# Rescheduling the last layer's output-projection tail: product order, early operand loads and residual fetches

A Trainium2 kernel in Tile, reviewed for correctness before it was run.

## The reference

~~~python
import jax, jax.numpy as jnp
from jax import lax
import numpy as np
D_MODEL = 2048
BATCH = 1
SEQ = 256
DEPTH = 2
HEAD_DIM = 128
ROPE_THETA = 10000.0
BLOCK_Q = 128
EPS = 1e-6
NEG_INF = -1e30
A_HEADS = 8
A_KV_HEADS = 2
IDX_HEADS = 16
IDX_DIM = 128
IDX_TOPK = 256
CONV_CH = 1024
CONV_WIDTH = 31
C_HEADS = 8
N_BRANCH = 3
A_WIDTH = A_HEADS * HEAD_DIM
A_KV_WIDTH = A_KV_HEADS * HEAD_DIM
C_WIDTH = C_HEADS * HEAD_DIM
SPLITS = (A_WIDTH, A_KV_WIDTH, A_KV_WIDTH, A_WIDTH,
          IDX_HEADS * IDX_DIM, IDX_DIM, IDX_HEADS,
          2 * CONV_CH, CONV_CH,
          C_WIDTH, C_WIDTH, C_WIDTH, C_WIDTH,
          N_BRANCH * D_MODEL)
IN_WIDTH = sum(SPLITS)
kernel_name = "hybrid_dsa_conformer_stickbreak_block"
def rms_norm(x, w):
    xf = x.astype(jnp.float32)
    y = xf * lax.rsqrt(jnp.mean(xf * xf, axis=-1, keepdims=True) + EPS)
    return (y * w.astype(jnp.float32)).astype(x.dtype)
def layer_norm(x, w, b):
    xf = x.astype(jnp.float32)
    mu = jnp.mean(xf, axis=-1, keepdims=True)
    var = jnp.mean(jnp.square(xf - mu), axis=-1, keepdims=True)
    y = (xf - mu) * lax.rsqrt(var + EPS)
    return (y * w.astype(jnp.float32) + b.astype(jnp.float32)).astype(x.dtype)
def rope_tables(seq, dim):
    inv = 1.0 / (ROPE_THETA ** (jnp.arange(0, dim, 2, dtype=jnp.float32) / dim))
    ang = jnp.arange(seq, dtype=jnp.float32)[:, None] * inv[None, :]
    return jnp.cos(ang), jnp.sin(ang)
def apply_rope(x, cos, sin):
    half = x.shape[-1] // 2
    xf = x.astype(jnp.float32)
    x1, x2 = xf[..., :half], xf[..., half:]
    c, s = cos[None, :, None, :], sin[None, :, None, :]
    return jnp.concatenate([x1 * c - x2 * s, x2 * c + x1 * s], axis=-1).astype(x.dtype)
def split_points():
    return [int(o) for o in np.cumsum(np.array(SPLITS))[:-1]]
def dsa_attention(q, k, v, qi, ki, wi, top_k):
    b, s, h, dh = q.shape
    g = h // A_KV_HEADS
    gather = jax.vmap(lambda arr, ids: arr[ids])
    outs = []
    for start in range(0, s, BLOCK_Q):
        end = start + BLOCK_Q
        tq = start + jnp.arange(BLOCK_Q)
        causal = jnp.arange(end)[None, :] <= tq[:, None]
        rel = jnp.einsum('bthd,bsd->bhts', qi[:, start:end].astype(jnp.float32), ki[:, :end].astype(jnp.float32))
        score = jnp.einsum('bhts,bth->bts', jax.nn.relu(rel), wi[:, start:end].astype(jnp.float32))
        score = jnp.where(causal[None], score, NEG_INF)
        kk = min(top_k, end)
        _, idx = lax.top_k(score, kk)
        valid = idx <= tq[None, :, None]
        ks = gather(k, idx)
        vs = gather(v, idx)
        qb = q[:, start:end].reshape(b, BLOCK_Q, A_KV_HEADS, g, dh)
        logits = jnp.einsum('btcgd,btncd->btcgn', qb.astype(jnp.float32), ks.astype(jnp.float32)) * (dh ** -0.5)
        logits = jnp.where(valid[:, :, None, None, :], logits, NEG_INF)
        p = jax.nn.softmax(logits, axis=-1)
        o = jnp.einsum('btcgn,btncd->btcgd', p.astype(v.dtype), vs)
        outs.append(o.reshape(b, BLOCK_Q, h * dh))
    return jnp.concatenate(outs, axis=1)
def stick_breaking_attention(q, k, v):
    b, s, h, dh = q.shape
    outs = []
    for start in range(0, s, BLOCK_Q):
        end = start + BLOCK_Q
        tq = start + jnp.arange(BLOCK_Q)
        strict = (jnp.arange(end)[None, :] < tq[:, None])[None, None]
        z = jnp.einsum('bthd,bshd->bhts', q[:, start:end].astype(jnp.float32), k[:, :end].astype(jnp.float32)) * (dh ** -0.5)
        log_beta = jax.nn.log_sigmoid(z)
        log_keep = jnp.where(strict, jax.nn.log_sigmoid(-z), 0.0)
        after = lax.cumsum(log_keep, axis=3, reverse=True) - log_keep
        a = jnp.where(strict, jnp.exp(log_beta + after), 0.0)
        o = jnp.einsum('bhts,bshd->bthd', a.astype(v.dtype), v[:, :end])
        outs.append(o.reshape(b, BLOCK_Q, h * dh))
    return jnp.concatenate(outs, axis=1)
def conformer_conv(u, conv_w, conv_b, ln_w, ln_b):
    a, gt = jnp.split(u, 2, axis=-1)
    y = a * jax.nn.sigmoid(gt)
    y = lax.conv_general_dilated(y, conv_w.astype(y.dtype), window_strides=(1,),
                                 padding=[(CONV_WIDTH - 1, 0)],
                                 dimension_numbers=('NWC', 'WIO', 'NWC'),
                                 feature_group_count=CONV_CH) + conv_b
    y = layer_norm(y, ln_w, ln_b)
    return jax.nn.silu(y)
def hybrid_layer(x, norm_w, w_in, conv_w, conv_b, cln_w, cln_b, w_a_out, w_b_out, w_c_out, w_out, cos, sin, top_k):
    b, s, _ = x.shape
    h = rms_norm(x, norm_w)
    proj = h @ w_in
    (qa, ka, va, za, qi, ki, wi, ub, zb, qc, kc, vc, zc, gates) = jnp.split(proj, split_points(), axis=-1)
    qa = apply_rope(qa.reshape(b, s, A_HEADS, HEAD_DIM), cos, sin)
    ka = apply_rope(ka.reshape(b, s, A_KV_HEADS, HEAD_DIM), cos, sin)
    va = va.reshape(b, s, A_KV_HEADS, HEAD_DIM)
    qi = apply_rope(qi.reshape(b, s, IDX_HEADS, IDX_DIM), cos, sin)
    ki = apply_rope(ki.reshape(b, s, 1, IDX_DIM), cos, sin)[:, :, 0]
    wi = wi * (IDX_HEADS ** -0.5) * (IDX_DIM ** -0.5)
    y_a = (dsa_attention(qa, ka, va, qi, ki, wi, top_k) * jax.nn.silu(za)) @ w_a_out
    y_b = (conformer_conv(ub, conv_w, conv_b, cln_w, cln_b) * jax.nn.silu(zb)) @ w_b_out
    qc = qc.reshape(b, s, C_HEADS, HEAD_DIM)
    kc = kc.reshape(b, s, C_HEADS, HEAD_DIM)
    vc = vc.reshape(b, s, C_HEADS, HEAD_DIM)
    y_c = (stick_breaking_attention(qc, kc, vc) * jax.nn.silu(zc)) @ w_c_out
    g = jax.nn.sigmoid(gates).reshape(b, s, N_BRANCH, D_MODEL)
    merged = g[:, :, 0] * y_a + g[:, :, 1] * y_b + g[:, :, 2] * y_c
    return x + merged @ w_out
def setup_inputs(seed: int = 0) -> dict:
    key = jax.random.key(seed)
    ks = jax.random.split(key, 14)
    f32 = jnp.float32
    nrm = lambda k, shape, scale: jax.random.normal(k, shape, f32) * scale
    return {
        "x": nrm(ks[0], (BATCH, SEQ, D_MODEL), 1.0),
        "norm_w": 1.0 + nrm(ks[1], (DEPTH, D_MODEL), 0.02),
        "w_in": nrm(ks[2], (DEPTH, D_MODEL, IN_WIDTH), D_MODEL ** -0.5),
        "conv_w": nrm(ks[3], (DEPTH, CONV_WIDTH, 1, CONV_CH), CONV_WIDTH ** -0.5),
        "conv_b": nrm(ks[4], (DEPTH, CONV_CH), 0.01),
        "conv_ln_w": 1.0 + nrm(ks[5], (DEPTH, CONV_CH), 0.02),
        "conv_ln_b": nrm(ks[6], (DEPTH, CONV_CH), 0.01),
        "w_a_out": nrm(ks[7], (DEPTH, A_WIDTH, D_MODEL), A_WIDTH ** -0.5),
        "w_b_out": nrm(ks[8], (DEPTH, CONV_CH, D_MODEL), CONV_CH ** -0.5),
        "w_c_out": nrm(ks[9], (DEPTH, C_WIDTH, D_MODEL), C_WIDTH ** -0.5),
        "w_out": nrm(ks[10], (DEPTH, D_MODEL, D_MODEL), (2.0 * D_MODEL) ** -0.5),
        "final_norm_w": 1.0 + nrm(ks[11], (D_MODEL,), 0.02),
    }
def reference(x, norm_w, w_in, conv_w, conv_b, conv_ln_w, conv_ln_b, w_a_out, w_b_out, w_c_out, w_out, final_norm_w):
    seq = x.shape[1]
    top_k = min(IDX_TOPK, seq // 4)
    cos, sin = rope_tables(seq, HEAD_DIM)
    for i in range(DEPTH):
        x = hybrid_layer(x, norm_w[i], w_in[i], conv_w[i], conv_b[i], conv_ln_w[i], conv_ln_b[i],
                         w_a_out[i], w_b_out[i], w_c_out[i], w_out[i], cos, sin, top_k)
    return rms_norm(x, final_norm_w)
_drawn_inputs = setup_inputs
def setup_inputs(seed=0):
    import zlib
    import numpy as np
    out = dict(_drawn_inputs(seed))
    spreads = {}
    factors = {'norm_w': 4.499, 'conv_b': 8.0, 'conv_ln_w': 8.0, 'conv_ln_b': 8.0, 'final_norm_w': 2.91}
    for name, (base, spread) in spreads.items():
        noise = np.random.default_rng([zlib.crc32(name.encode()), seed]).standard_normal(out[name].shape)
        drawn = base * np.exp(spread * noise) if base else spread * noise
        out[name] = __import__('jax').numpy.asarray(drawn.astype(out[name].dtype))
    for name, factor in factors.items():
        out[name] = (out[name] * factor).astype(out[name].dtype)
    return out
~~~

## The kernel before

This version passed the check below.

Parts that the change does not touch are left out, as marked.

~~~python
from contextlib import ExitStack, contextmanager, nullcontext
from functools import partial
import concourse.bass as bass
import concourse.tile as tile
from concourse import mybir
from concourse._compat import with_exitstack
F32 = mybir.dt.float32
F32R = mybir.dt.float32r
AF = mybir.ActivationFunctionType
ALU = mybir.AluOpType
AX = mybir.AxisListType
P = 128
S = 256
NT = S // P
D = 2048
KD = D // P
CW = 1024
KC = CW // P
DEPTH = 2
NH = 8
NIH = 16
TOPK = 64
TAPS = 31
PRE = 2
RAWS = 5
PARTS = 2
LOADS = 5
LATER = 10
URGENT = 10 ** 6
PAD = TAPS - 1
EPS = 1e-6
NEG = -1e30
TAKEN = -3e38
SCALE = float(128 ** -0.5)
WI_SCALE = float(16 ** -0.5 * 128 ** -0.5)
O_QA, O_KA, O_VA, O_ZA = 0, 1024, 1280, 1536
O_QI, O_KI, O_WI = 2560, 4608, 4736
O_UA, O_UG, O_ZB = 4752, 5776, 6800
O_QC, O_KC, O_VC, O_ZC, O_G = 7824, 8848, 9872, 10896, 11920
P_CW, P_CB, P_LW, P_LB, P_END = 0, 248, 256, 264, 272
C_NW, C_ID, C_ONE, C_CB, C_SM, C_UP, C_COS, C_SIN, C_PR = (
    0, 32, 160, 288, 544, 672, 800, 1056, 1312)
C_END = C_PR + DEPTH * P_END
W_IN = ([((c, 512),) for c in (O_QA, O_QA + 512, O_ZA, O_ZA + 512)] +
# ... lines 45 to 47 left out
W_OUT = [((c, 512),) for c in range(0, D, 512)]
# ... lines 49 to 72 left out
def trunk(ctx: ExitStack, tc: tile.TileContext, x, w_in, xt, w_a, w_b, w_c, w_out,
# ... lines 74 to 78 left out
    cp = ctx.enter_context(tc.tile_pool(name="consts", bufs=1))
    wp = ctx.enter_context(tc.tile_pool(name="weights", bufs=1))
    sp = ctx.enter_context(tc.tile_pool(name="slots", bufs=1))
    tp = ctx.enter_context(tc.tile_pool(name="temps", bufs=1))
    dp = ctx.enter_context(tc.tile_pool(name="scratch", bufs=1, space=bass.MemoryType.DRAM))
    ap = ctx.enter_context(tc.tile_pool(name="acc", bufs=2, space=bass.MemoryType.PSUM))
    mp = ctx.enter_context(tc.tile_pool(name="mm", bufs=2, space=bass.MemoryType.PSUM))
    cst = cp.tile([P, C_END], F32, name="cst")
    xin = x.rearrange("(t p) d -> p t d", p=P)
    first = [None]
    fixed = [False]
    def issue_after(ins):
        return nullcontext() if fixed[0] else tc.issue_after(ins)
    def queued():
        return issue_after(first[0].ins) if first[0] is not None else nullcontext()
    x0n = cp.tile([P, C_ID + S], F32, name="x0n")
    idle = tp.tile([P, P], F32, tag="dg", bufs=1, name="idle")
    nc.vector.memset(idle, 0.0)
    eps = cp.tile([P, 1], F32, name="eps")
# ... lines 98 to 101 left out
    ar = cp.tile([P, 2048], F32, name="ar")
# ... lines 103 to 105 left out
    upper_r, ones_r = (cp.tile([P, P], F32R, name=n) for n in ("upper_r", "ones_r"))
# ... lines 107 to 115 left out
    def slot(dt=F32):
        return sp.tile([P, KC, S], dt, tag="s8", bufs=13, name=nm("s8"))
# ... lines 118 to 139 left out
    def mm_tile():
        return mp.tile([P, 1024], F32, tag="mm", name=nm("mm"))
    def acc_tile():
        return ap.tile([P, 512], F32, tag="acc", bufs=4, name=nm("acc"))
    def t4():
        return tp.tile([P, 1024], F32, tag="t4", bufs=4, name=nm("t4"))
    def ev():
        return tp.tile([P, 512], F32, tag="ev", bufs=3, name=nm("ev"))
    def small(w=16, bufs=8):
        return tp.tile([P, w], F32, tag=f"sm{w}", bufs=bufs, name=nm("sm"))
# ... lines 150 to 189 left out
    def drain(after):
# ... lines 191 to 193 left out
        if pace[0][calls[0]] == "0":
            return
        while waiting and waiting[0][0] <= 0:
            with issue_after(after.ins):
                for f in waiting.pop(0)[1]:
# ... lines 199 to 209 left out
    def load_unit(w, k0, kn, segs, dst=None):
        n = sum(c for _, c in segs)
        raw = wp.tile([P, kn, n], F32, tag="raw", bufs=RAWS, name=nm("raw"))
        if dst is None:
            dst = (wp.tile([P, kn, n], F32R, tag=t, bufs=3, name=nm(t)) for t in ("wh", "wl"))
# ... lines 215 to 265 left out
    def away(srcs, tmp, soon=False):
# ... lines 267 to 269 left out
        z = dp.tile([n, 4, 32, 4, k * 32], F32, tag=f"z{k}", bufs=4, name=nm("z"))
# ... lines 271 to 280 left out
    def turned(srcs, use, later=LATER, tmp=None, soon=False):
        n = len(srcs)
        if tmp is None:
            tmp = tp.tile([P, n * 512], F32, tag="zt", bufs=1, name=nm("zt"))
        c = srcs[0].shape[1]
        z = away([v.rearrange("p (k e) -> p k e", e=P) for v in srcs], tmp[:, :n * c], soon)
        def rest():
            y = tp.tile([P, n * 512], F32, tag="zy", bufs=1, name=nm("zy"))
# ... lines 289 to 295 left out
    def blocks(v):
        return v.rearrange("p k (u i) -> p k u i", i=32)
    def chunk_F(w, c0, act, nk, use, later=LATER):
        turned(chunk_N(w, [(c0, 512)], act, nk), use, later)
    def total(acc, dst):
# ... lines 301 to 326 left out
    def token_products(accs, n, w_, act, k0, ku, nk, ts, first_k=0):
        for i, j in ((0, 0), (1, 0), (0, 1)):
            for t, acc in zip(ts, accs):
                for k in range(ku):
                    a = part(act, i, k0 + k, 1, slice(t * P, (t + 1) * P))[:, 0, :]
                    mm = mult(acc[:, :n], a, w_[j][:, k, :], k0 + k == first_k and i == 0 and j == 0,
                              k0 + k == nk - 1 and j == 1)
        return mm
    def token_accs():
# ... lines 336 to 350 left out
    def pieces(n):
        v = tp.tile([P, 512], F32R, tag="ev", bufs=3, name=nm("ev"))
# ... lines 353 to 363 left out
    def va_pair():
        v = sp.tile([P, 2, NT, 2 * P], F32R, tag="va", bufs=1, name=nm("va"))
        return [v[:, i] for i in range(2)]
    ring, spare = [0], [0]
    def raw_unit(w, k0, c0, n=512):
        ring[0] += 1
        if ring[0] % (RAWS + 1) or ring[0] < spare[0]:
            raw = wp.tile([P, 2, 512], F32, tag="raw", bufs=RAWS, name=nm("raw"))
        else:
            raw = sp.tile([P, 2, 512], F32, tag="va", bufs=1, name=nm("va"))
        last_raw[0] = nc.sync.dma_start(raw[:, :, :n], source(w, k0, 2, c0, n))
        return raw
    def plain(w, k0, c0, act, banks, start, stop, nk=2):
        st = Step(lambda: raw_unit(w, k0, c0), None)
        def mm(w_):
            for i, j in ((0, 0), (1, 0), (0, 1)):
                for t, bank in enumerate(banks()):
                    for k in range(2):
                        a = part(act, i, k0 + k, 1, slice(t * P, (t + 1) * P))[:, 0, :]
                        m = mult(bank, a, w_[j][:, k, :], start and i + j + k == 0, stop and j == 1 and k == 1)
            return m
        st.mm = mm
        return st
    def once(make):
        kept = []
        def get():
            if not kept:
                kept.append(make())
            return kept[0]
# ... lines 393 to 399 left out
    class Seven:
        def __init__(self, w, cols, act, sums, lead=7, own=None, adds=False, room=None, wide=False, copy_at=0):
            self.banks = banks = {}
            self.steps = {}
            def bank(n):
                if n not in banks:
                    if wide:
                        banks.update(zip("XY" if n in "XY" else "ZW", wide_accs()))
# ... lines 408 to 413 left out
            area = [ar[:, h * 1024:(h + 1) * 1024].rearrange("p (k c) -> p k c", k=2) for h in range(2)]
            homes = area if own is None and room is None else {}
            third = {}
            def after_raw():
                return issue_after(last_raw[0].ins) if last_raw[0] is not None else nullcontext()
            def two(h):
                if own is not None or room is not None:
                    homes[h] = (own() if room is None else room[0]())[:, h * 1024:(h + 1) * 1024].rearrange("p (k c) -> p k c", k=2)
                with after_raw():
                    nc.sync.dma_start(homes[h], block(0, 1, h))
            def three(h):
                g = ("ph", "pl")[h]
                if room is not None:
                    third[h] = room[1]()[:, h * 1024:(h + 1) * 1024].rearrange("p (k c) -> p k c", k=2)
                elif own is not None:
                    third[h] = area[h]
                else:
                    third[h] = tp.tile([P, 1024], F32, tag=g, bufs=1, name=nm(g)).rearrange("p (k c) -> p k c", k=2)
                with after_raw():
                    nc.sync.dma_start(third[h], block(1, 1, h))
            def first_adds(h):
                nc.gpsimd.dma_start(third[h], block(0, 1, h), accum_op=ALU.add)
            def first_sums(h):
                if own is not None:
                    with in_turn():
                        raw = self.steps["M1", h].raw
                        nc.vector.tensor_add(raw, raw, homes[h])
                    return
                with in_turn():
                    if adds in (1, 2, 4):
                        nc.vector.tensor_add(homes[h], homes[h], self.steps["M1", h].raw)
                        return
                    nc.vector.tensor_add(third[h], third[h], homes[h])
                    nc.vector.tensor_add(homes[h], homes[h], self.steps["M1", h].raw)
            def second_sum(h):
                if own is not None:
                    if adds:
                        nc.gpsimd.dma_start(homes[h], block(1, 1, h), accum_op=ALU.add)
                    with in_turn():
                        if not adds:
                            nc.vector.tensor_add(homes[h], homes[h], third[h])
                        nc.vector.tensor_add(third[h], third[h], self.steps["M1", h].raw)
                    return
                with in_turn():
                    nc.vector.tensor_add(homes[h], third[h], homes[h] if adds == 4 else self.steps["M1", h].raw)
                if adds == 4:
                    first_adds(h)
            def last_sum(h):
                if adds > 1:
                    nc.gpsimd.dma_start((homes if own is None else third)[h], block(1, 0, h), accum_op=ALU.add)
                    return
                if own is not None:
                    with in_turn():
                        nc.vector.tensor_add(third[h], third[h], self.steps["M2", h].raw)
# ... lines 468 to 470 left out
            def product(name, a, k0, t, to, start, load, late=False):
                for h in range(2):
                    def mm(w_, h=h):
                        for i, j in ((0, 0), (1, 0), (0, 1)):
                            for k in range(2):
                                m = mult(bank(to), part(a, i, k0 + h * 2 + k, 1, slice(t * P, (t + 1) * P))[:, 0, :],
                                         w_[j][:, k, :], start and h + i + j + k == 0, False)
                        return m
                    self.steps[name, h] = Step(partial(load, h), mm, 0.5, late)
            def unit_of(k, n):
                return lambda h: raw_unit(w, k * 4 + h * 2, cols[n])
            product("M1", act, 0, 0, "X", True, unit_of(0, 0))
            product("M5", sums, 4, 1, "W", True, lambda h: homes[h] if own is None else self.steps["M1", h].raw, True)
            product("M6", sums, 0, 0, "Y", False, lambda h: (homes if own is None else third)[h], True)
            product("M2", act, 4, 0, "X", False, unit_of(1, 0))
            product("M7", sums, 0, 1, "Y", False, lambda h: (third if own is None else homes)[h], True)
            product("M3", sums, 4, 0, "Z", False, unit_of(1, 1))
            product("M4", act, 4, 1, "Y", False, lambda h: (homes if own is None else third)[h], True)
            st = self.steps
            for h in range(2):
                if lead:
                    st["M5", h].at(-PARTS - lead, partial(two, h), True)
                    st["M5", h].at(-PARTS - (lead + 1 if own is None else 3), partial(three, h), True)
                st["M1", h].at(-PARTS + (own is not None) - 3 * (lead > 12), partial(first_sums, h), True)
                if adds in (1, 2) and own is None:
                    st["M5", h].at(-PARTS - lead + 2, partial(first_adds, h), True)
                st["M5", h].at(-PARTS + 1, partial(second_sum, h), True)
                if lead > 10:
                    st["M6", h].at(-PARTS + 1, partial(last_sum, h), True)
                else:
                    st["M2", h].at(-PARTS + 2, partial(last_sum, h), True)
            self.two, self.three = two, three
            held = once(ev)
            def copied(n, get):
                with tc.high_priority(offset=URGENT):
                    nc.scalar.copy(get(), bank(n))
            st["M1", 1].at(copy_at, partial(copied, "X", lambda: bank("Y")))
            st["M5", 1].at(0, partial(copied, "W", held))
            def fork(n):
                with tc.high_priority(offset=URGENT):
                    nc.vector.tensor_sub(bank(n), held(), bank("Y"))
            st["M6", 1].at(0, partial(fork, "Z"))
            st["M7", 1].at(0, partial(fork, "W"))
        def __getitem__(self, key):
            return self.steps[key]
    def gather(spec, **named):
        lists = {n: list(v) for n, v in named.items() if isinstance(v, list)}
        out = []
        for word in spec.split():
# ... lines 520 to 523 left out
            else:
                g, p = n.split(".")
                out += [named[g][p, h] for h in range(2)] if len(p) == 2 else [named[g][p[:2], "ab".index(p[2])]]
        assert not any(lists.values()), {n: len(v) for n, v in lists.items()}
        return out
    def run(steps, extra=()):
        n = len(steps)
        events = {}
        for i, st in enumerate(steps):
            for off, early, f in st.events:
                events.setdefault((max(i + off, -PARTS), early), []).append(f)
        steps = [*steps, *extra]
        got = 0
        for s in range(-PARTS, n):
            while got < len(steps) and got <= s + PARTS + LOADS:
                if not steps[got].late:
                    steps[got].raw = steps[got].load()
                got += 1
            for f in events.pop((s, True), ()):
                f()
            if s + PARTS < len(steps):
                st = steps[s + PARTS]
                if st.raw is None:
                    st.raw = st.load()
                st.parts = (st.raw, *(wp.tile([P, 2, 512], F32R, tag=t, bufs=3, name=nm(t))[:, :, :st.raw.shape[-1]] for t in ("wh", "wl")))
                high(st.parts)
                low(st.parts, st.cost == 1)
            if s < 0:
                continue
# ... lines 553 to 557 left out
        for key in sorted(events):
            for f in events[key]:
                f()
        return [st.parts for st in steps[n:]]
    def rsqrt_mean(ssum, n, buf=None):
        w_ = ssum.shape[-1]
# ... lines 564 to 588 left out
    def pair(n):
        return tuple(tp.tile([P, n], F32R, tag=t, bufs=1, name=nm(t)) for t in ("ph", "pl"))
# ... lines 591 to 621 left out
    def gate_use(k, o, b, done, y, alone=True):
        sg = t4().rearrange("p (u k i) -> p u k i", k=4, i=32)
        nc.scalar.activation(sg, y, AF.Silu if alone else AF.Sigmoid)
        yield 1
        while (done() if done is not None else False):
            advance(stages[0])
        if not alone:
            nc.vector.tensor_mul(sg, y, sg)
        nc.vector.tensor_mul(y, sg, blocks(o[:, k:k + 4, :]).rearrange("p k u i -> p u k i"))
        split(blocks(hi(b, k, 4)), blocks(lo(b, k, 4)), by_feature(y))
    def gate(c0, o, b, w, hx, done=None, attended=None):
        for k in range(0, KC, 4):
            chunk_F(w, c0 + k * P, hx, KD, partial(gate_use, k, o, b, (lambda k=k: done.count(k // 4) < NT) if done is not None else None, alone=done is attended),
                    LATER + 2 if k else LATER - 1)
    def products_of(yT, pr, j, q, dst, bias=False):
        for c in range(j * 4, j * 4 + 4):
# ... lines 638 to 641 left out
    def tap(yT, cv, pr, c, q):
        wq = pr[:, P_CW + c * TAPS + q:P_CW + c * TAPS + q + 1]
        o = cv[:, c, :]
        nc.vector.scalar_tensor_tensor(o, yT[:, c, q:q + S], wq, o, op0=ALU.mult, op1=ALU.add)
    def x_squares(xc, ssq, q, ts, offset=URGENT):
        n = xc[0].shape[-1]
        sq = ev()
        with tc.high_priority(offset=offset):
            for xt, t in zip(xc, ts):
                nc.scalar.activation(sq[:, :n], xt, AF.Square, accum_out=ssq[:, t, q:q + 1])
    def x_parts_F(xn, k, nw, y):
# ... lines 653 to 662 left out
    x1 = dp.tile([NT, P, D], F32, name="x1")
# ... lines 664 to 673 left out
    for layer in range(DEPTH):
# ... lines 675 to 681 left out
        rb = tp.tile([P, S], F32, tag="rb", bufs=1, name=nm("rb"))
# ... lines 683 to 890 left out
        yT = sp.tile([P, KC, S + PAD], F32, tag="yT", bufs=1, name=nm("yT"))
# ... lines 892 to 898 left out
        def wide():
            return tp.tile([P, 1024], F32, tag="zt", bufs=1, name=nm("zt")).rearrange("p (t f) -> p t f", t=NT)
# ... lines 901 to 964 left out
        wi2 = tp.tile([P, NIH // 2], F32, tag="wi2", bufs=1, name=nm("wi2"))
# ... lines 966 to 1218 left out
        def stick(h0, stuck=stuck, qcT=qcT, kcT=kcT, vcr=vcr, diag=diag):
# ... lines 1220 to 1277 left out
            for q in range(4):
                for n, (i, j) in enumerate(((0, 0), (0, 1), (1, 0))):
                    nc.tensor.matmul(po[:, q * S:(q + 1) * S], vp[i][:, q * P:(q + 1) * P],
                                     wp_[j][:, q * S:(q + 1) * S], start=q % 2 == 0 and n == 0, stop=False,
                                     skip_group_check=True)
            for q in range(4):
# ... lines 1284 to 1295 left out
        ring[0], spare[0] = 0, 10 ** 9
        run(gather("q*8 y*3 g.M1a y g.M5a g.M1b y g.M5b g.M6a y g.M6b g.M2a y g.M2b g.M7a g.M7b y g.M4a c g.M4b c*3 g.M3a d g.M3b d*3 z*8 v*8",
                   g=kg, q=qs, y=za, c=kc_, d=kd_, z=zb, v=vs))
        while len(attended) < 2 * NT:
# ... lines 1300 to 1310 left out
        def conv_norm(cv=cv, pr=pr):
            yT = sp.tile([P, KC, S + PAD], F32, tag="yT", bufs=1, name=nm("yT")).rearrange("p k t -> p (k t)")
            red = yT[:, :4 * S]
            def folded(a, b):
                with issue_after(newest_parts[1].ins):
                    nc.vector.tensor_add(red, a, b)
                yield 1
# ... lines 1318 to 1351 left out
        mgs = Lazy(2, lambda: slot().rearrange("p a b -> p (a b)").rearrange("p (j t d) -> p j t d", j=2, t=NT))
        def mg(j, t, mgs=mgs):
            return mgs[j // 2][:, j % 2, t, :]
        mx = Lazy(KD // 4, lambda: parts(4)[0])
        mf = Lazy(1, slot)
        def use_m(j, y, mx=mx, mf=mf):
            split(blocks(hi(mx, j * 4, 4)), blocks(lo(mx, j * 4, 4)), by_feature(y))
            if j < 2:
                nc.scalar.copy(blocks(mf[0][:, j * 4:j * 4 + 4, :]), by_feature(y))
# ... lines 1361 to 1371 left out
        for j in range(2):
            g = chunk_N(w, [(O_G + j * 512, 512)], hx, KD)
            with tc.high_priority():
                gated(g, [mg(j, t) for t in range(NT)])
            if j == 0:
                settle()
        gc = parts(KC)
        last = layer == DEPTH - 1
        warm_sqrt()
        if last:
            ssq = small(8).rearrange("p (t j) -> p t j", t=NT)
            xfr = Lazy(NT, lambda: slot().rearrange("p a b -> p (a b)"))
# ... lines 1384 to 1387 left out
        nwn = cst[:, C_NW + (DEPTH - 1) * KD:C_NW + DEPTH * KD]
        def residual(c0, n):
            xc = t4()[:, :NT * n].rearrange("p (t d) -> p t d", t=NT)
            if layer == 0:
                nc.sync.dma_start(xc, xin[:, :, c0:c0 + n])
            else:
                nc.sync.dma_start(xc, x1[:, :, c0:c0 + n].rearrange("t p d -> p t d"))
            return xc
        def emit_x(xc, accs, q, c0, ts):
            n = xc.shape[-1]
            with tc.high_priority(offset=URGENT):
                if getattr(accs, "whole", None) is not None:
                    nc.vector.tensor_add(xc, accs.whole, xc)
                else:
                    for a_, t in zip(accs, ts):
                        nc.vector.tensor_add(xc[:, t, :], a_, xc[:, t, :])
            if last:
                sq = ev()
                for t in ts:
                    with tc.high_priority(offset=URGENT):
                        nc.scalar.activation(sq[:, :n], xc[:, t, :], AF.Square, accum_out=ssq[:, t, q:q + 1])
                    nc.vector.tensor_mul(xfr[t][:, c0:c0 + n], xc[:, t, :], fwl[0][:, c0:c0 + n])
            else:
                x_squares([xc[:, t, :] for t in ts], ssq, q, ts)
                turned([xc[:, t, :] for t in ts], partial(x_parts_F, xn, c0 // P, nwn), LATER - (2, 2, 4, 5)[q],
                       t4() if q % 2 else None)
        def store_x(xc, c0):
            if not last:
                n = xc.shape[-1]
                nc.scalar.dma_start(x1[:, :, c0:c0 + n].rearrange("t p d -> p t d"), xc)
        gb = Lazy(KC // 4, lambda: parts(4)[0])
        wc, wb, wo = w_c[layer], w_b[layer], w_out[layer]
        held = {}
        def keep_gate(b, j, g):
            if b:
                held[b, j] = sg = t4().rearrange("p (t d) -> p t d", t=NT)
                gated(g, [sg[:, t, :] for t in range(NT)])
            else:
                gated(g, [mg(j, t) for t in range(NT)])
        def merged(b, j, y):
            sg = held.pop((b, j), None)
            with in_turn() if b == 1 else nullcontext():
                merge(b, j, y, sg)
            if b == 1:
                with in_turn():
                    turned([mg(j, t) for t in range(NT)], partial(use_m, j), LATER - 2 * last - 3 * (not last and j in (1, 3)), soon=True)
        kept_x = {}
        def output(q, banks, k0):
            if last and q == 3:
                return []
            def finished():
                xc = kept_x.pop(q)
                emit_x(xc, banks(), q, q * 512, list(range(NT)))
                store_x(xc, q * 512)
            def ask():
                kept_x[q] = residual(q * 512, 512)
            banks = once(banks or wide_accs)
            steps = [plain(wo, k, q * 512, mx, banks, k == 0, k == KD - 2) for k in range(k0, KD, 2)]
            steps[-1].at(1, finished).at(-4, ask)
            return steps
        def gates(b, j, lead=7, own=None, adds=False):
            c0 = O_G + b * D + j * 512
            g = Seven(w, (c0, c0 + 512), hx, sums, lead, own, adds)
            rest = [[plain(w, k0, c0 + i * 512, hx, lambda i=i: [g.bank(v) for v in ("XY", "ZW")[i]], False, k0 == KD - 2)
                     for k0 in range(KC, KD, 2)] for i in range(2)]
            for i in range(2):
                rest[i][-1].at(1, lambda i=i: keep_gate(b, j + i, [g.bank(v) for v in ("XY", "ZW")[i]]))
            return g, rest[0], rest[1]
        def products(b, wy, j, gx):
            return chunk_steps(wy, j * 512, gx, KC, partial(merged, b, j), wide_accs)
        def gate_steps(c0, o, b, done):
            out = []
            for k in range(0, KC, 4):
                def use(y, k=k):
                    return gate_use(k, o, b, lambda: done.count(k // 4) < NT, y, alone=False)
                out += chunk_steps(w, c0 + k * P, hx, KD, lambda a, use=use, k=k: turned(a, use, LATER + 2 if k else LATER - 1),
                                   None)
            return out
        def norm():
            flush()
            start(conv_norm())
        p0 = 0 if last else 2
        osums = Lazy(2, lambda: parts(4)[0])
        def output_sums(*ks):
            with tc.high_priority():
                differences([mf[0][:, i * 4 + ks[0]:i * 4 + ks[0] + 2, :] for i in range(2)], osums, ks)
        g0, c0, d0 = gates(0, 2, 6, once(lambda: slot().rearrange("p a b -> p (a b)")), 2)
        g2, c2, d2 = gates(2, 0, 6, None, 2)
# ... lines 1476 to 1478 left out
        y0, y2, y1 = ([products(b, wy, j, gx) for j in range(4)] for b, wy, gx in ((0, w_a[layer], ga), (2, wc, gc), (1, wb, gb)))
        zg = Seven(w, (O_ZB, O_ZB + 512), hx, sums, 7, None, 2)
        apart = [once(wide_accs) for _ in range(2)]
        zc, zd = ([plain(w, k0, O_ZB + i * 512, hx, apart[i], k0 == KC, k0 == KD - 2) for k0 in range(KC, KD, 2)]
                  for i in range(2))
        def gate_summed(i):
            vs = [ev() for _ in range(NT)]
            for t, (v, n) in enumerate(zip(vs, ("XY", "ZW")[i])):
                with tc.high_priority():
                    nc.scalar.copy(v, apart[i]()[t])
                with in_turn():
                    nc.vector.tensor_add(v, zg.bank(n), v)
            turned(vs, partial(gate_use, i * 4, cv, gb, lambda: bool(stages), alone=False), LATER if i else LATER - 1)
        zg["M4", 1].at(1, partial(gate_summed, 0))
        zg["M3", 1].at(1, partial(gate_summed, 1))
        for i, st in enumerate((y1[2][3], f1[0]) if not last else (f1[2], f1[3])):
            st.at(0, partial(output_sums, i * 2, i * 2 + 1))
        if last:
            zd[3].at(0, lambda: nc.sync.dma_start(fwl[0], fnw.partition_broadcast(P)))
        if last:
            places = [once(lambda: slot().rearrange("p a b -> p (a b)")) for _ in range(2)]
            o = Seven(wo, (0, 512), mx, osums, 13, None, 4, places)
            n = Seven(wo, (1024, 1536), mx, osums, 11, None, 4, None, True)
            qs = {q: output(q, lambda g=g, v=v: [g.bank(i) for i in v], KC)
                  for q, g, v in ((0, o, "XY"), (1, o, "ZW"), (2, n, "XY"), (3, n, "ZW"))}
        else:
            c, d = 2 - p0, 3 - p0
            places = [once(lambda: slot().rearrange("p a b -> p (a b)")) for _ in range(2)]
            o = Seven(wo, (p0 * 512, p0 * 512 + 512), mx, osums, 10, None, 4, places, True)
            n = Seven(wo, (c * 512, d * 512), mx, osums, 9, None, 4, None, False, 5)
            qs = {q: output(q, lambda g=g, v=v: [g.bank(i) for i in v], KC)
                  for q, g, v in ((c, n, "XY"), (d, n, "ZW"), (p0, o, "XY"), (p0 + 1, o, "ZW"))}
        begin = "g.M1a y g.M5a g.M1b y g.M5b y g.M6a y g.M6b y g.M2a y g.M2b y g.M7a y g.M7b "
        rest = "g.M3a c g.M3b c g.M4a d g.M4b c c d*3"
        z2 = gate_steps(O_ZC, qcT, gc, stuck)
        y0, y2, y1 = (sum(v, []) for v in (y0, y2, y1))
        steps = z2
        z2_end = len(steps)
        thin = begin.replace("M6a y", "M6a").replace("M7a y", "M7a")
        steps += gather(begin + "g.M3a c g.M3b c d c g.M4a d g.M4b c d*2", g=g0, y=y0[:8], c=c0, d=d0)
        steady = len(steps) + 4
        steps += gather(thin + rest, y=y0[8:14], g=g2, c=c2, d=d2)
        at_norm = len(steps) + 16
        steps += gather(thin + rest, g=h2, y=y0[14:] + y2[:4], c=e2, d=f2)
        steps += gather("y g.M1a y g.M5a g.M1b y g.M5b y g.M6a y g.M6b y g.M2a c g.M2b c g.M7a c g.M7b c g.M4a d g.M4b d g.M3a d g.M3b d",
                        g=zg, y=y2[4:10], c=zc, d=zd)
        steps += gather(thin + rest, y=y2[10:], g=g1, c=c1, d=d1)
        if last:
            steps += gather("y*2 " + begin.replace("M6a y", "M6a").replace("M2a y", "M2a") + rest, g=h1, y=y1[:8], c=e1, d=f1)
        else:
            steps += gather("y*2 " + begin.replace("M6a y", "M6a").replace("M2a y", "M2a") +
                            "g.M3a c g.M3b c g.M4a c g.M4b c y*4", g=h1, y=y1[:12], c=e1)
        def no_products():
            with in_turn():
                for f in halves:
                    f()
            pace[0] = "0"
        steps[z2_end + 14].at(0, lambda: pace.__setitem__(0, "z"), True)
        steps[12].at(0, no_products, True)
        steps[12].at(0, lambda: urgent.__setitem__(0, True), True)
        steps[steady - 1].at(0, lambda: urgent.__setitem__(0, False))
        steps[at_norm].at(0, norm)
        c, d = 2 - p0, 3 - p0
        if last:
            steps += gather("o.M1a y o.M1b y*2 o.M5a y o.M5b y o.M6a y o.M6b y*2 o.M7a o.M7b o.M2a o.M2b o.M3a o.M3b "
                            "o.M4a e o.M4b e n.M1a f n.M1b f n.M5a e n.M5b e n.M6a f n.M6b f "
                            "n.M7a n.M7b n.M2a n.M2b n.M3a c n.M3b c n.M4a c n.M4b c",
                            n=n, o=o, y=y1[8:], c=qs[2], e=qs[0], f=qs[1])
        else:
            second = ("n.M1a h n.M1b h*3 y n.M5a y n.M5b y n.M6a n.M6b y n.M2a n.M2b n.M7a n.M7b "
                       "o.M1a c o.M1b d o.M5a c o.M5b d o.M6a n.M4a o.M6b n.M4b c*2 o.M2a d o.M2b o.M7a o.M7b n.M3a n.M3b d "
                       "o.M3a e o.M3b e o.M4a e o.M4b e f*4")
            steps += gather(second, n=n, o=o, y=y1[12:], h=f1, c=qs[c], d=qs[d], e=qs[p0], f=qs[p0 + 1])
        extra = []
        if not last:
            extra = [plain(w_in[layer + 1], k0, O_UG, None, None, False, False) for k0 in range(0, 2 * PRE, 2)]
        order = ExitStack()
        pass
        pass
        ring[0], spare[0] = 0, 4 * RAWS
        early_parts = run(steps, extra)
        fixed[0] = False
        order.close()
        if not last:
            continue
        known, half = small(2), small(2)
        with tc.high_priority(offset=URGENT):
            nc.vector.reduce_sum(known, ssq[:, :, :3], axis=AX.X)
            nc.vector.tensor_scalar(half, known, -0.5 / D, -0.5 * EPS, op0=ALU.mult, op1=ALU.add)
            nc.vector.tensor_scalar(known, known, 1.0 / D, EPS, op0=ALU.mult, op1=ALU.add)
        c0, width = 1536, 512
        xc = residual(c0, width)
        head = [n.bank("Z"), n.bank("W")]
        accs = [head[0], acc_tile()]
        nc.vector.tensor_add(xc[:, 1, :], head[1], xc[:, 1, :])
        oh, ol = ([slot(F32R).rearrange("p (k a) t -> p k (a t)", a=2) for _ in range(2)] for _ in range(2))
        for k0 in range(0, KC, 2):
            ks = slice(k0 % 4, k0 % 4 + 2)
            unit(w_out[layer], KC + k0, 2, [(c0, width)], dst=(oh[k0 // 4][:, ks, :], ol[k0 // 4][:, ks, :]))
        for t in range(NT):
            m, r, b = (small(1) for _ in range(3))
            kn, hf, ss = known[:, t:t + 1], half[:, t:t + 1], ssq[:, t, 3:4]
            if t < NT - 1:
                for h in range(2):
                    token_products([accs[t]], width, (oh[h], ol[h]), mx, KC + h * 4, 4, KD, [t])
                emit_x(xc, [accs[t]], 3, c0, [t])
            else:
                token_products([accs[t]], width, (oh[0], ol[0]), mx, KC, 4, KD, [t], KC)
                token_products([accs[t]], width, (oh[1], ol[1]), mx, KC + 4, 2, KD - 2, [t], KC)
                with tc.high_priority(offset=URGENT):
                    nc.vector.tensor_add(xc[:, t, :], accs[t], xc[:, t, :])
                sa, kn, hf = (small(1) for _ in range(3))
                sq = ev()
                for j, (pt, s_) in enumerate(((acc_tile(), sa), (acc_tile(), ss))):
                    js = slice(j * 256, (j + 1) * 256)
                    for q, (i, v) in enumerate(((0, oh), (1, oh), (0, ol))):
                        for k in range(2):
                            mult(pt[:, :256], part(mx, i, KD - 2 + k, 1, slice(t * P, (t + 1) * P))[:, 0, :],
                                 v[1][:, 2 + k, js], q == 0 and k == 0, q == 2 and k == 1)
                    with tc.high_priority(offset=URGENT):
                        nc.vector.tensor_add(xc[:, t, js], pt[:, :256], xc[:, t, js])
                        nc.scalar.activation(sq[:, js], xc[:, t, js], AF.Square, accum_out=s_)
                        if j == 0:
                            nc.vector.tensor_mul(xfr[t][:, c0:c0 + 256], xc[:, t, js], fwl[0][:, c0:c0 + 256])
                with tc.high_priority(offset=URGENT):
                    nc.vector.tensor_scalar(kn, sa, 1.0 / D, known[:, t:t + 1], op0=ALU.mult, op1=ALU.add)
                    nc.vector.tensor_scalar(hf, sa, -0.5 / D, half[:, t:t + 1], op0=ALU.mult, op1=ALU.add)
                    nc.vector.tensor_mul(xfr[t][:, c0 + 256:D], xc[:, t, js], fwl[0][:, c0 + 256:D])
            with tc.high_priority(offset=URGENT):
                nc.scalar.activation(r, ss, AF.Sqrt, scale=1.0 / D, bias=kn)
# ... lines 1609 to 1636 left out
def kernel(x, norm_w, w_in, conv_w, conv_b, conv_ln_w, conv_ln_b, w_a_out, w_b_out, w_c_out, w_out,
# ... lines 1638 to 1644 left out
    params = np.concatenate([cw, col(conv_b, KC), col(conv_ln_w, KC), col(conv_ln_b, KC)],
                            axis=2)
    ins = {
        "x": np.asarray(x).reshape(S, D), "w_in": in_units(w_in, W_IN),
        "xt": np.concatenate([col(norm_w, KD).reshape(P, -1),
# ... lines 1650 to 1656 left out
    for name, a in ins.items():
        a = np.ascontiguousarray(a)
        arrays[f"in_{name}_dram"] = a
        args.append(nc.dram_tensor(f"in_{name}_dram", a.shape, mybir.dt.from_np(a.dtype), kind="ExternalInput").ap())
    args.append(nc.dram_tensor("out_0_dram", (S, D), F32, kind="ExternalOutput").ap())
# ... lines 1662 to 1666 left out
~~~

## The change

The change retunes the end of the last layer, where two seven-product blocks (`o` and `n`) compute the output projection beside the last branch-1 products. Block `o` now runs its products without an `e` step between them. The plain steps `e` and `f` are spread through block `n`, whose fixed operands are fetched much earlier (lead 18 instead of 11). Residual columns are requested two steps sooner and queued behind the newest weight load, so that they do not delay the weight stream. The first layer's schedule is meant to stay as it was.

~~~diff
--- before.py
+++ after.py
@@ -490,9 +490,9 @@
             for h in range(2):
                 if lead:
                     st["M5", h].at(-PARTS - lead, partial(two, h), True)
                     st["M5", h].at(-PARTS - (lead + 1 if own is None else 3), partial(three, h), True)
-                st["M1", h].at(-PARTS + (own is not None) - 3 * (lead > 12), partial(first_sums, h), True)
+                st["M1", h].at(-PARTS + (own is not None) - 3 * (lead == 13), partial(first_sums, h), True)
                 if adds in (1, 2) and own is None:
                     st["M5", h].at(-PARTS - lead + 2, partial(first_adds, h), True)
                 st["M5", h].at(-PARTS + 1, partial(second_sum, h), True)
                 if lead > 10:
@@ -1429,9 +1429,9 @@
             with in_turn() if b == 1 else nullcontext():
                 merge(b, j, y, sg)
             if b == 1:
                 with in_turn():
-                    turned([mg(j, t) for t in range(NT)], partial(use_m, j), LATER - 2 * last - 3 * (not last and j in (1, 3)), soon=True)
+                    turned([mg(j, t) for t in range(NT)], partial(use_m, j), LATER - (2 if last else 3 * (j in (1, 3))), soon=True)
         kept_x = {}
         def output(q, banks, k0):
             if last and q == 3:
                 return []
@@ -1439,12 +1439,13 @@
                 xc = kept_x.pop(q)
                 emit_x(xc, banks(), q, q * 512, list(range(NT)))
                 store_x(xc, q * 512)
             def ask():
-                kept_x[q] = residual(q * 512, 512)
+                with issue_after(last_raw[0].ins) if last else nullcontext():
+                    kept_x[q] = residual(q * 512, 512)
             banks = once(banks or wide_accs)
             steps = [plain(wo, k, q * 512, mx, banks, k == 0, k == KD - 2) for k in range(k0, KD, 2)]
-            steps[-1].at(1, finished).at(-4, ask)
+            steps[-1].at(1, finished).at(-6 if last else -4, ask)
             return steps
         def gates(b, j, lead=7, own=None, adds=False):
             c0 = O_G + b * D + j * 512
             g = Seven(w, (c0, c0 + 512), hx, sums, lead, own, adds)
@@ -1497,9 +1498,9 @@
             zd[3].at(0, lambda: nc.sync.dma_start(fwl[0], fnw.partition_broadcast(P)))
         if last:
             places = [once(lambda: slot().rearrange("p a b -> p (a b)")) for _ in range(2)]
             o = Seven(wo, (0, 512), mx, osums, 13, None, 4, places)
-            n = Seven(wo, (1024, 1536), mx, osums, 11, None, 4, None, True)
+            n = Seven(wo, (1024, 1536), mx, osums, 18, None, 4, None, True)
             qs = {q: output(q, lambda g=g, v=v: [g.bank(i) for i in v], KC)
                   for q, g, v in ((0, o, "XY"), (1, o, "ZW"), (2, n, "XY"), (3, n, "ZW"))}
         else:
             c, d = 2 - p0, 3 - p0
@@ -1539,11 +1540,11 @@
         steps[steady - 1].at(0, lambda: urgent.__setitem__(0, False))
         steps[at_norm].at(0, norm)
         c, d = 2 - p0, 3 - p0
         if last:
-            steps += gather("o.M1a y o.M1b y*2 o.M5a y o.M5b y o.M6a y o.M6b y*2 o.M7a o.M7b o.M2a o.M2b o.M3a o.M3b "
-                            "o.M4a e o.M4b e n.M1a f n.M1b f n.M5a e n.M5b e n.M6a f n.M6b f "
-                            "n.M7a n.M7b n.M2a n.M2b n.M3a c n.M3b c n.M4a c n.M4b c",
+            steps += gather("o.M1a y o.M1b y*2 o.M5a y o.M5b y o.M6a y o.M6b y o.M7a y o.M7b o.M2a o.M2b o.M3a o.M3b o.M4a o.M4b "
+                            "e n.M1a e n.M1b f*2 n.M5a n.M5b e n.M6a e n.M6b f n.M7a n.M7b f n.M2a n.M2b "
+                            "n.M3a c n.M3b c n.M4a c n.M4b c",
                             n=n, o=o, y=y1[8:], c=qs[2], e=qs[0], f=qs[1])
         else:
             second = ("n.M1a h n.M1b h*3 y n.M5a y n.M5b y n.M6a n.M6b y n.M2a n.M2b n.M7a n.M7b "
                        "o.M1a c o.M1b d o.M5a c o.M5b d o.M6a n.M4a o.M6b n.M4b c*2 o.M2a d o.M2b o.M7a o.M7b n.M3a n.M3b d "
@@ -1566,9 +1567,10 @@
             nc.vector.reduce_sum(known, ssq[:, :, :3], axis=AX.X)
             nc.vector.tensor_scalar(half, known, -0.5 / D, -0.5 * EPS, op0=ALU.mult, op1=ALU.add)
             nc.vector.tensor_scalar(known, known, 1.0 / D, EPS, op0=ALU.mult, op1=ALU.add)
         c0, width = 1536, 512
-        xc = residual(c0, width)
+        with issue_after(last_raw[0].ins):
+            xc = residual(c0, width)
         head = [n.bank("Z"), n.bank("W")]
         accs = [head[0], acc_tile()]
         nc.vector.tensor_add(xc[:, 1, :], head[1], xc[:, 1, :])
         oh, ol = ([slot(F32R).rearrange("p (k a) t -> p k (a t)", a=2) for _ in range(2)] for _ in range(2))
~~~

## The check

The check is the build for the chip, then a run in the instruction-level simulator with its race detector on. The run must end, and the outputs must be finite and agree with the reference within bounds. The ways it can end:

A. it passes
B. a data race: two accesses to the same memory (SBUF, PSUM or DRAM) that nothing orders, a PSUM bank conflict among them
C. a semaphore race: a wait that different increments can meet, or an increment or clear that is not ordered with a wait and can change what the wait sees
D. deadlock or hang: instructions wait on each other for ever, whether the build finds the cycle, the simulator stops, or the run times out
E. NaN or inf turns up in an output or on the way
F. wrong values: finite, but they differ from the reference by more than the check allows
G. a read of memory that was never written or still holds another tile's data, or an access out of bounds
H. the build refuses the kernel: no space, an operand or instruction that the hardware rules do not allow, or a check of the builder such as low-precision accumulation
I. the chip stops the program with an error

## The review, before the run

Positions below count from the start of the last `gather`. Step i is split into parts at s = i-2 and multiplied at s = i.

**Step accounting.** The new string uses eight `y` (`y1[8:]` has 16-8 = 8). It uses four each of `e`, `f` and `c` (k from 8 to 14 by 2) and fourteen halves each of `o` and `n`. That makes 48 steps, so the `assert not any(lists.values())` holds.

**`ar` and `ph`/`pl`, reused by `n` (riskiest).** With lead 18, `n.M5a` at 28 and `n.M5b` at 29 put `three` at 7 and 8 and `two` at 8 and 9.
- The previous owner is `h1`. Its string ends `g.M4a d g.M4b c c d*3`, so `h1.M4b` is at -6 and its last read of `homes` is at s = -8. `h1.M7b` at -13 last reads `third` at s = -15.
- `o` takes its operands from `places`, so it touches neither area.
- The new loads therefore follow the last old reader in code order by at least 15 steps. The tracked dependencies order the rest.

**In-place operand chain of `n`.**
- `first_sums` runs at 21 and 23. The `M1` raws are loaded by then, since loads run to s+7.
- M5 reads `homes` at 26 and 27; `second_sum` rewrites it at 27 and 28.
- M6 reads it at 29 and 31; `last_sum` accumulates at 30 and 32; M4 reads at 42 and 44.
- `third` gets `first_adds` at 27 and 28; M7 reads it at 33 and 34.
- Every read precedes its overwrite.

**Chain of `o`.** M1, M5 and M6 keep their positions. M7 now reads `third` at 11 and 13, after the accumulates at 4 and 6. M4 reads `homes` at 18 and 19, after 8 and 10.

**`lead == 13`.** `o` keeps the -3 shift, and `n` with lead 18 keeps shift 0 as before. A hidden block with another lead above 12 would only form its first sum three steps later, still before M5 reads it.

**PSUM.**
- For `o`, X is copied to Y at 2, Z is forked at 11 and W at 15. M3 starts at 18, M4 at 20, `e` at 22 and `f` at 26.
- For `n`, the copy is at 25, W is saved at 29, and the forks are at 33 and 36. M2 starts at 38, M3 at 40, `c` at 41 and M4 at 44.
- No addition reaches Y before both forks, nor Z or W before its own.
- Accumulating onto engine-written Y, Z and W needs written bits already set, as the Trainium skill's "PSUM — Partial Sum Buffer" states. Pool use and bank-wide 512-column products are unchanged.

**`mx` written before use (least trusted, since the lines that count the delay down are left out).**
- `y1`'s third chunk ends at 6, and `e` first reads `mx[2]` at 22 (21 before).
- Its fourth chunk now ends at 14 instead of 13, with `mx[3]` first read at 30 instead of 29.
- With cost 0.5 for block halves, steps 16–29 total 9. The old steps 15–28 also total 9, against `later` = 8. The raw step count also matches, so the proven margin is kept.
- `LATER - (2 if last else 3 * (j in (1, 3)))` equals the old expression in both layers.

**Residuals and slots.**
- `ask` runs at 26, 31 and 41, and `finished` at 33, 38 and 48. At most two `xc` are live before the tail, against four `t4` slots. The held branch-1 gates are gone by about 15.
- `issue_after(last_raw...)` points at a load already traced on the same queue, so it makes no backward edge. The load frees its slot through weight splits that do not need the residual.
- `held` (29–36) and one `sq` fit the three `ev` slots.
- `oh` and `ol` still come last in the slot order.

**Other.** Layer 0 keeps `-4` and `nullcontext()`. Shapes, dtypes, signs and summation terms are unchanged. `ssq` columns 0–2 are still written before `known`; the event at 48 runs after the loop, inside `run`.

Chances: A 0.87, B 0.02, C 0.01, D 0.03, E 0.01, F 0.03, G 0.02, H 0.005, I 0.005.

Forecast: A

## The result

The version passed the check. It also gave the right result on a Trainium2 chip.

## An earlier try

An earlier version of this change read memory that it had not written, or went out of bounds:

~~~text
RuntimeError: Attempt to read data for sbuf tensor s8_3121_16715 (id: 2843) accessed memory that's potentially conflicting with
  - s8_1621_8714 (line 117, id: 1484)
~~~

From that version to this one:

~~~diff
--- before.py
+++ after.py
@@ -1424,19 +1424,19 @@
                 gated(g, [sg[:, t, :] for t in range(NT)])
             else:
                 gated(g, [mg(j, t) for t in range(NT)])
         def merged(b, j, y):
             sg = held.pop((b, j), None)
             with in_turn() if b == 1 else nullcontext():
                 merge(b, j, y, sg)
             if b == 1:
                 with in_turn():
-                    turned([mg(j, t) for t in range(NT)], partial(use_m, j), LATER - (1 + (j < 2) if last else 3 * (j in (1, 3))), soon=True)
+                    turned([mg(j, t) for t in range(NT)], partial(use_m, j), LATER - (2 if last else 3 * (j in (1, 3))), soon=True)
         kept_x = {}
         def output(q, banks, k0):
             if last and q == 3:
                 return []
             def finished():
                 xc = kept_x.pop(q)
                 emit_x(xc, banks(), q, q * 512, list(range(NT)))
                 store_x(xc, q * 512)
             def ask():
~~~

## Which parts matter

Each of these was run through the same check:

- the change without its part at lines 494 to 494 (from `st["M1", h].at(-PARTS + (own is not None) - 3 * (lead > 12), partial(f`) of the kernel before: passed the check
- the change without its part at lines 1433 to 1433 (from `turned([mg(j, t) for t in range(NT)], partial(use_m, j), LATER - 2 * l`) of the kernel before: passed the check
- the change without its part at lines 1443 to 1446 (from `kept_x[q] = residual(q * 512, 512)`) of the kernel before: passed the check

## Why

**The chunk that becomes `mx[2]` and `mx[3]`.** In the last layer, steps `e` and `f` multiply rows 8 to 15 of `mx`. `use_m` splits chunk j into `mx[j]`, and `turned(..., soon=True)` queues that work behind a countdown. Nothing in the printed lines ties the countdown to the first reader: whether the split precedes the multiplication depends on how much step cost lies between them.

Count positions from the start of the new `gather`. The third `y` chunk sits at 1, 3, 4 and 6, and `e` first reads `mx[2]` at 22. The fourth sits at 8, 10, 12 and 14, and `e` first reads `mx[3]` at 30. Block halves cost 0.5; taking plain steps as 1, steps 7–21 sum to 9.5 and steps 15–29 also sum to 9.5. In the old string the same sums were 9 (7–20) and 9.5 (14–28). The new order therefore shortens neither gap.

The countdown must also stay the same. `LATER - (2 if last else 3 * (j in (1, 3)))` gives 8 for every j in the last layer, as before. The earlier try had `1 + (j < 2) if last`, which gives 9 for j = 2 and 3 and leaves j = 0 and 1 at 8. That line is the only difference between the two versions, and the try stopped on a read of an `s8` tile whose bytes still belonged to an older `s8` tile. One unit of delay was therefore enough to break the kernel. The natural reading is that a product on `mx[2]` or `mx[3]` came in the code before its split. The message does not say which tile it was, and the lines that count the delay down are left out.

The run with the old form of this line passed too, as it must, since both forms give equal numbers.

**Fixed operands of `n`.** With lead 18, `two` runs at 8 and 9 and `three` at 7 and 8, because `n.M5` stands at 28 and 29. If the preceding block `h1` uses `ar` in the usual way, its `M4b` stands at -6 and its operand is last split at -8. The new loads come later in code order, so the tracked dependencies hold them behind those reads. A lead of 35 would move the second half's load in front of that read and spoil it (not run).

**In-place sums.** With `adds` equal to 4:
- `first_sums` runs at 21 and 23, before each M1 split in the same trip.
- M5 is split at 26 and 27, and `second_sum` rewrites `homes` at 27 and 28.
- M6 is split at 29 and 31, and `last_sum` adds at 30 and 32.
- M7 reads `third` at 33 and 34, after `first_adds` at 27 and 28.
- M4 is split at 42 and 44.

The condition `lead == 13` leaves the shift of `n` at 0. Without that part, `first_sums` moves to 18 and 20; the M1 raws are loaded by then, since loading runs seven steps ahead. That run passed, so this part concerns timing.

**PSUM additions.** X is copied to Y at 25, W is held at 29, and the forks run at 33 and 36. M2 starts at 38, `c` at 41 and M4 at 44, so after the copy Y takes M6 (31 and 33), which both forks include, and M7 (35 and 36), which the W fork includes; nothing else is added to Y before both forks.

**Residual loads.** `ask` runs at 26, 31 and 41 and `finished` at 33, 38 and 48, so two `xc` tiles at most are live before the tail. `issue_after(last_raw[0].ins)` names a load already traced on the same queue. Without this part the kernel passed as well.

Lead 18, the new string and the `issue_after` in the tail were not run apart from the rest.

## On a chip

The Trainium skill's "PSUM — Partial Sum Buffer" says that the chip does not guard the written-bits that additions onto Y, Z and W rely on, and that the bits persist from earlier kernels. The printed check does not say what bit state the simulator starts from; this version is also reported right on a Trainium2 chip.

## The review in hindsight

The forecast was right. The deciding step was the one marked least trusted: "steps 16–29 total 9. The old steps 15–28 also total 9, against `later` = 8." The earlier try confirms that this was the sensitive place, since a countdown of 9 for chunks 2 and 3 failed.

The review set 9 against 8 but did not say that the room was about one unit, nor did it give the sum for `mx[2]`. Counted from the same point as the review's sums, steps 8–21 give 9, against 8.5 for steps 8–20 of the old string.

There is one small slip: "No addition reaches Y before both forks" leaves out M6 and M7, which add to Y before the forks by design; the conclusion is unaffected. The review also took it as given that `h1` uses `ar` for its fixed operands.

It correctly treated `lead == 13` and the new form of the `LATER` expression as harmless to the result; the runs without those parts passed.

## What to carry to other kernels

When work is released by a countdown rather than by its consumer, recount the step costs between producer and first reader after every reordering, for each chunk, and compare the sum with the delay. Here one more unit of delay on two chunks turned a passing schedule into a read of a slot that still held another tile. When a load into reused memory is moved earlier, find the last reader of the previous contents in code order and check that the load still comes after it.
